# A change to a kernel

A Trainium2 kernel in raw Bass. Each change is traced through the code before it is run; then its result is given, and at the end why.

## The inputs

From the reference program:

~~~python
D_MODEL = 1024
BATCH = 1
SEQ = 1024
DEPTH = 2
DEC_BATCH = 8
DEC_SEQ = 1
PAST_LEN = 256
PAGE_SIZE = 128
N_MIXERS = 2
N_A_LAYERS = (DEPTH + 1) // 2
N_B_LAYERS = DEPTH // 2
WINDOWS = (128, 512, 2048)
DILATIONS = (1, 4, 16)
N_GROUPS = 3
A_HEADS = 8
A_HEAD_DIM = 64
A_BLOCK = 128
R_HEADS = 4
R_QK_DIM = D_MODEL // R_HEADS
R_V_DIM = 2 * R_QK_DIM
R_CHUNK = 128
FFN_HIDDEN = ((8 * D_MODEL + 3 * 256 - 1) // (3 * 256)) * 256
ROPE_THETA = 10000.0
EPS = 1e-6
kernel_name = "dilated_window_retention_hybrid_step"
_drawn_inputs = setup_inputs
def setup_inputs(seed: int = 0) -> dict:
    key = jax.random.key(seed)
    ks = jax.random.split(key, 24)
    f32 = jnp.float32
    def nrm(k, shape, scale):
        return scale * jax.random.normal(k, shape, f32)
    a_width = A_HEADS * A_HEAD_DIM
    r_in = R_HEADS * (2 * R_QK_DIM + 2 * R_V_DIM)
    return {
        "x_prompt": nrm(ks[0], (BATCH, SEQ, D_MODEL), 1.0),
        "x_sample": nrm(ks[1], (DEC_BATCH, DEC_SEQ, D_MODEL), 1.0),
        "cache_kv_g0": nrm(ks[2], (N_A_LAYERS, DEC_BATCH, min(WINDOWS[0], PAST_LEN), 2, A_HEADS, A_HEAD_DIM), 1.0),
        "cache_kv_g1": nrm(ks[3], (N_A_LAYERS, DEC_BATCH, min(WINDOWS[1], PAST_LEN), 2, A_HEADS, A_HEAD_DIM), 1.0),
        "cache_kv_g2": nrm(ks[4], (N_A_LAYERS, DEC_BATCH, min(WINDOWS[2], PAST_LEN), 2, A_HEADS, A_HEAD_DIM), 1.0),
        "state_retention": nrm(ks[5], (N_B_LAYERS, DEC_BATCH, R_HEADS, R_QK_DIM, R_V_DIM), 1.0),
        "mix_norm": 1.0 + nrm(ks[6], (DEPTH, D_MODEL), 0.1),
        "ffn_norm": 1.0 + nrm(ks[7], (DEPTH, D_MODEL), 0.1),
        "a_w_qkv": nrm(ks[8], (N_A_LAYERS, D_MODEL, N_GROUPS * 3 * a_width), D_MODEL ** -0.5),
        "a_q_norm": 1.0 + nrm(ks[9], (N_A_LAYERS, N_GROUPS, A_HEAD_DIM), 0.1),
        "a_k_norm": 1.0 + nrm(ks[10], (N_A_LAYERS, N_GROUPS, A_HEAD_DIM), 0.1),
        "a_w_o": nrm(ks[11], (N_A_LAYERS, a_width, D_MODEL), a_width ** -0.5),
        "r_w_in": nrm(ks[12], (N_B_LAYERS, D_MODEL, r_in), D_MODEL ** -0.5),
        "r_out_norm": 1.0 + nrm(ks[13], (N_B_LAYERS, R_HEADS, R_V_DIM), 0.1),
        "r_w_o": nrm(ks[14], (N_B_LAYERS, R_HEADS * R_V_DIM, D_MODEL), (R_HEADS * R_V_DIM) ** -0.5),
        "f_w_gate": nrm(ks[15], (DEPTH, D_MODEL, FFN_HIDDEN), D_MODEL ** -0.5),
        "f_w_up": nrm(ks[16], (DEPTH, D_MODEL, FFN_HIDDEN), D_MODEL ** -0.5),
        "f_w_down": nrm(ks[17], (DEPTH, FFN_HIDDEN, D_MODEL), FFN_HIDDEN ** -0.5),
    }
def setup_inputs(seed=0):
    import zlib
    import numpy as np
    out = dict(_drawn_inputs(seed))
    spreads = {}
    factors = {'a_q_norm': 2.956}
    for name, (base, spread) in spreads.items():
        noise = np.random.default_rng([zlib.crc32(name.encode()), seed]).standard_normal(out[name].shape)
        drawn = base * np.exp(spread * noise) if base else spread * noise
        out[name] = __import__('jax').numpy.asarray(drawn.astype(out[name].dtype))
    for name, factor in factors.items():
        out[name] = (out[name] * factor).astype(out[name].dtype)
    return out
~~~

## The kernel

This version passes the check below. Parts that the changes do not touch are left out, as marked.

~~~python
from contextlib import ExitStack
import concourse.bass as bass
from concourse import mybir
F32 = mybir.dt.float32
F32R = mybir.dt.float32r
ALU = mybir.AluOpType
ACT = mybir.ActivationFunctionType
AX = mybir.AxisListType
P = 128
D = 1024
KC = D // P
NS, NP = 8, 1024
T = NS + NP
TG = 3
TS = T // TG
MT = 1 + NP // P
UW = 2048
HC = UW // KC
G, H, DH = 3, 8, 64
AW = H * DH
RH, RQ, RV = 4, 256, 512
FF = 2816
FG = FF // HC
EPS = 1e-6
NB = 6
SLOTS = 3
CS = 3
RS = 4
QKV_J, WO_J, FFN_J, R1_J, RO_J = 6 * MT, 8 * TG, 12 + 8 * TG, 12 + 2 * MT + 12, 8 * TG
J_QKV = 0
J_WO = J_QKV + G * QKV_J
J_FFN0 = J_WO + WO_J
J_R1 = J_FFN0 + FG * FFN_J
J_RO = J_R1 + RH * R1_J
J_FFN1 = J_RO + RH * RO_J
U_QKV = 0
U_WO = U_QKV + 6 * G
U_FFN0 = U_WO + 3
U_R1 = U_FFN0 + 3 * FG
U_RO = U_R1 + 6 * RH
U_FFN1 = U_RO + 3 * RH
# ... lines 42 to 51 left out
def free(j, i=0, per=0):
    return i * (per // NB) + (j // NB + 1)
def drain(j, i=0, per=0):
    return i * (per // NB) + (j // NB + 2)
def tile_columns(m):
    return 0 if m == 0 else NS + P * (m - 1)
def trunk(nc, x, w, c, kv_cache, state_in, y, kv_p, kv_s, ret_p, ret_s, scratch):
    qkv_dram, acc_dram, q_dram, k_dram, v_dram, g_dram = scratch
    ctx = ExitStack()
    def sb(name, shape, dt=F32, scope=None):
        return (scope or ctx).enter_context(nc.sbuf_tensor(name, shape, dt))
    def sem(name):
        return ctx.enter_context(nc.semaphore(name))
    xT = sb("xT", [P, KC, T])
# ... lines 66 to 68 left out
    gains = sb("gains", [P, 4, KC])
    small = sb("small", [P, 2])
    epsb = small[:, 0:1]
# ... lines 72 to 82 stand in the diff
    ropeS = sb("ropeS", [P, MT, DH], scope=B)
    qkg = sb("qkg", [P, 2 * G, DH], scope=B)
    junk = sb("junk", [P, 2, HC], scope=B)
    ss = sb("ss", [P, 2, 4], scope=B)
    rq = sb("rq", [P, 2, 4], scope=B)
# ... lines 88 to 90 left out
    qs = sb("qs", [P, 4, DH], scope=B)
    ot = sb("ot", [P, NB, HC], scope=B)
    B.close()
# ... lines 94 to 106 stand in the diff
    bS = sb("bS", [P, 2, NS, H], scope=A)
    bl = sb("bl", [NS * H, 4], scope=A)
    B = ExitStack()
# ... lines 110 to 128 left out
    bV = sb("bV", [P, NS, 2, AW], scope=B2)
    B2.close()
    B.close()
    B = ExitStack()
# ... lines 133 to 140 left out
    A = ExitStack()
# ... lines 142 to 169 left out
    ps = ctx.enter_context(nc.psum_tensor("ps", [P, 8, 512], F32))
# ... lines 171 to 173 left out
    job_done = sem("job_done")
    drained = [sem(f"drained{b}") for b in range(NB)]
    x_loaded = [sem(f"x_loaded{t}") for t in range(TG)]
# ... lines 177 to 191 stand in the diff
    q_turned, k_turned, aq_ready, ak_ready = (sem(n) for n in ("q_turned", "k_turned", "aq_ready", "ak_ready"))
# ... lines 193 to 195 left out
    cb_loaded = [sem(f"cb_loaded{b}") for b in range(CS)]
# ... lines 197 to 203 stand in the diff
    r_loaded = [sem(f"r_loaded{b}") for b in range(RS)]
    k_up, kd_ready, rs_done, sT_ready, qd_ready, ro_done, up_done, st_ready = (
        sem(n) for n in ("k_up", "kd_ready", "rs_done", "sT_ready", "qd_ready", "ro_done", "up_done", "st_ready"))
    rsq_half, rsq_added = sem("rsq_half"), sem("rsq_added")
    rsq_ready, rsum_done, rroot_ready, rstep, y_ready, y_hi, y_lo = (
        sem(n) for n in ("rsq_ready", "rsum_done", "rroot_ready", "rstep", "y_ready", "y_hi", "y_lo"))
# ... lines 210 to 214 left out
    zl_step, zr_ready, zo_ready, zo_turned, zy_step, zy_hi, zy_lo = (
# ... lines 216 to 222 stand in the diff
        if n == 0:
            eng.wait_ge(x_loaded[t], 16)
            return
        if n == 1 or n == 3:
            j = (J_WO + WO_J if n == 1 else J_RO + RH * RO_J) - 1
        else:
            j = J_FFN0 + FG * FFN_J - 1 - 8 * (TG - 1 - t)
        for jj in range(j - NB + 1, j + 1):
# ... lines 231 to 242 stand in the diff
                    .then_inc(raw_loaded[s], 16)
            first = U_RO // SLOTS + 1
            mixing = U_WO // SLOTS + 1
# ... lines 246 to 250 left out
            for b in range(NS):
                k = b % 2
                pool.wait_ge(b_loaded[k], 16 * 8 * (b // 2 + 1))
# ... lines 254 to 260 stand in the diff
                load(h, 0, first)
                load(h, 1, first)
                for ch in range(8):
                    pool.wait_ge(rsq_ready, h * 8 + (ch + 1))
                    pool.tensor_tensor(rsq[:, 0:2, :], rsq[:, 0:2, :], rsq[:, 2:4, :], ALU.add).then_inc(rsq_half, 1)
# ... lines 266 to 278 stand in the diff
                sp.dma_start(xT[:, :, tok(t)], x[:, :, tok(t)]).then_inc(x_loaded[t], 16)
            with sp.Fori(0, G) as g:
# ... lines 281 to 350 left out
            for m in range(NP // P):
# ... lines 352 to 354 left out
                             acc_dram[:, m * P:(m + 1) * P, :].rearrange("g p n -> p g n")).then_inc(cb_loaded[m % CS], 16)
# ... lines 356 to 362 stand in the diff
                n = kv_p[g].shape[0]
                for s in range(2):
                    sp.dma_start(kv_p[g][:, s, :], qkv_dram[g, 1 + s, T - n:T, :]).then_inc(copied, 16)
# ... lines 366 to 369 left out
            with sp.Fori(0, RH) as h:
# ... lines 371 to 378 left out
                for u in range(2):
                    for m in range(MT):
# ... lines 381 to 384 left out
                        sp.dma_start(v_dram[bass.ds(h, 1), tile_columns(m):tile_columns(m) + rows,
                                            u * HC:(u + 1) * HC].rearrange("a t n -> (a t) n"),
                                     rw[0:rows, n % 4, 0:HC]).then_inc(rstored[n % 4], 16)
                        n += 1
                for u in range(2):
# ... lines 390 to 396 stand in the diff
                            n += 1
            for b in range(4):
                sp.wait_ge(rstored[b], 16 * (RH * 36 // 4 + 1))
            sp.wait_ge(job_done, J_RO)
            sp.dma_start(eye8[:, :, :], c["eye8"]).then_inc(table_loaded, 16)
            with sp.Fori(0, RH) as h:
# ... lines 403 to 444 left out
                sp.sem_inc(sp_gate, 1)
                sp.dma_start(ret_p[head, :, :].rearrange("a (f p) n -> (a p) f n", p=P), state[:, :, :]).then_inc(state_stored, 16)
            for t in range(TG):
# ... lines 448 to 456 stand in the diff
        @block.scalar
        def _(act):
            def cut_hi(u, jobs, i=0, per_u=0, per_j=0):
                s = u % SLOTS
                act.wait_ge(raw_loaded[s], i * (16 * (per_u // SLOTS)) + 16 * (u // SLOTS + 1))
                if jobs:
# ... lines 463 to 503 stand in the diff
                    cut_hi(U_QKV + u + 2, u * MT, g, 6, QKV_J)
                    for m in range(MT):
                        jj = u * MT + m
                        b = jj % NB
                        act.wait_ge(job_done, g * QKV_J + (jj + 1))
                        if u < 4:
                            k = jj % 2
                            bank = ps[:, b, 0:HC].rearrange("p (h d) -> p h d", h=4)
                            for h in range(4):
                                act.activation(junk[:, k, h * DH:(h + 1) * DH], bank[:, h, :], ACT.Square,
                                               accum_out=ss[:, k, h:h + 1]).then_inc(head_sq, 1)
# ... lines 515 to 527 stand in the diff
                    act.wait_ge(s_done, 2 * f)
                act.activation(aq[:, :, :], ps[:, 0, :].rearrange("p (c t) -> p c t", c=4), ACT.Copy).then_inc(aq_ready, 1)
# ... lines 530 to 570 left out
            act.activation(oH[:, :, 0:NS], ps[:, 5, 0:4 * NS].rearrange("p (c t) -> p c t", c=4), ACT.Copy).then_inc(b_oh, 1)
# ... lines 572 to 613 stand in the diff
                def y_cut(ch):
# ... lines 615 to 644 left out
                for u in range(3):
                    cut_hi(U_RO + u + 2, J_RO + (0, 9, 18)[u], h, 3, RO_J)
# ... lines 647 to 676 stand in the diff
            def unit_ready(u, i=0, per=0):
                pe.wait_ge(lo_ready[u % SLOTS], hi_ready_at(u, i, per))
                return u % SLOTS
            def tokens_stationary(s, m, b):
# ... lines 681 to 689 stand in the diff
                    s = unit_ready(u0 + a, i, per_u)
                    for t in OUT_ORDER:
                        for dl in range(len(tiles)):
# ... lines 693 to 695 left out
                            wv = [[x_[:, s, (dl * 4 + k) * P:(dl * 4 + k + 1) * P] for x_ in (wH, wL)] for k in range(4)]
                            passes(ps[:, b, 0:TS], wv, [[x_[:, k, tok(t)] for x_ in (oh, ol)] for k in range(4)])\
# ... lines 698 to 712 stand in the diff
# ... lines 713 to 781 left out
            for m in range(NP // P):
# ... lines 783 to 785 left out
                for p in range(4):
                    mm = pe.transpose(ps[:, m % 2, p * P:(p + 1) * P], cp[:, p * P:(p + 1) * P], ident[:, :])
# ... lines 788 to 794 stand in the diff
            pe.wait_ge(b_diag, 1)
            for p in range(4):
                mm = pe.matmul(ps[:, 5, p * NS:(p + 1) * NS], bA[:, p * P:(p + 1) * P], bE[:, :], start=True, stop=True)
# ... lines 798 to 813 stand in the diff
                    for d in range(KC):
                        b = bank_free(j, i, FFN_J)
                        wv = [[x_[:, s, k * D + d * P:k * D + (d + 1) * P] for x_ in (wH, wL)] for k in range(2)]
# ... lines 817 to 826 stand in the diff
                    if u in (2, 3):
                        for m in range(MT):
                            tokens_stationary(s, m, bank_free(J_R1 + jj, h, R1_J)).then_inc(job_done, 1)
# ... lines 830 to 840 stand in the diff
                    pe.wait_ge(drained[q], free(J_RO + q, h, RO_J))
# ... lines 842 to 888 left out
                def before(n):
# ... lines 890 to 893 left out
                    if n == 3:
# ... lines 895 to 897 left out
                        for e in range(4):
                            mm = pe.transpose(ps[:, 6, e * NS:(e + 1) * NS], zo[:, e * P:(e + 1) * P], ident[0:NS, 0:NS])
                        mm.then_inc(zo_turned, 1)
# ... lines 901 to 908 stand in the diff
            tt, ts, stt = dve.tensor_tensor, dve.tensor_scalar, dve.scalar_tensor_tensor
            def cut_lo(u, i=0, per_u=0):
                s = u % SLOTS
# ... lines 912 to 940 stand in the diff
                dve.sem_inc(stored[b], 16)
            for b in range(4):
                dve.sem_inc(rstored[b], 16)
            for b in range(RS):
# ... lines 945 to 953 stand in the diff
                        continue
                    for m in range(MT):
# ... lines 956 to 961 stand in the diff
                        dve.wait_ge(rope_step, steps + 1)
                        for h, done in enumerate((rope_step, rope_step, rope_step, drained[b])):
# ... lines 964 to 969 left out
                        for a in range(2):
                            tt(qs[:, :, a * 32:(a + 1) * 32], qn[:, :, (1 - a) * 32:(2 - a) * 32],
                               ropeS[:, m:m + 1, a * 32:(a + 1) * 32].broadcast_to([P, 4, 32]), ALU.mult).then_inc(rope_step, 1)
# ... lines 973 to 978 stand in the diff
# ... lines 979 to 1090 left out
            def out_drain(u0, j0, i=0, per_u=0, per_j=0):
                j = j0
                for a, tiles in enumerate(OUT_TILES):
                    cut_lo(u0 + a + 2, i, per_u)
                    for t in OUT_ORDER:
                        for d in tiles:
                            dve.wait_ge(job_done, i * per_j + (j + 1))
                            tt(xT[:, d, tok(t)], ps[:, j % NB, 0:TS], xT[:, d, tok(t)], ALU.add).then_inc(drained[j % NB], 1)
# ... lines 1099 to 1119 stand in the diff
                        if t < 2 and d == 3 and not last:
                            cut_lo(u0 + 3 + t, i, 3)
# ... lines 1122 to 1137 stand in the diff
                        steps = h * (6 * 3) + 3 * n
                        dve.wait_ge(job_done, h * R1_J + (j1 + 2))
# ... lines 1140 to 1147 left out
                        dve.wait_ge(drained[b2], drain(j1 + 1, h, R1_J))
                        dve.wait_ge(drained[b1], drain(j1, h, R1_J))
# ... lines 1150 to 1157 stand in the diff
                def y_rest(ch):
# ... lines 1159 to 1210 left out
                tt(zy[:, 1, :, :], zy[:, 0, :, :], zg[:, :, :], ALU.mult).then_inc(zy_step, 1)
                dve.wait_ge(zy_hi, h + 1)
# ... lines 1213 to 1219 stand in the diff
def weight_units(a_w_qkv, a_w_o, r_w_in, r_w_o, f_w_gate, f_w_up, f_w_down):
# ... lines 1221 to 1239 left out
    for c0 in range(0, 3 * G * AW, HC):
# ... lines 1241 to 1244 left out
        for c0 in (h * RQ, D + h * RQ, 2 * D + h * RV, 2 * D + h * RV + HC, 4 * D + h * RV, 4 * D + h * RV + HC):
# ... lines 1246 to 1334 left out
~~~

## The check

Each version is built for the chip and then run in the instruction-level simulator with its race detector on. The run must end, and the outputs must be finite and agree with the reference within bounds. A version can fail by a data race, a semaphore race, a deadlock, NaN or inf, wrong values, a read of memory that it has not written, or a refusal by the build. The simulator fills memory that was never written with NaN and refuses most reads of bytes that still belong to an earlier tile. The race detector takes semaphore waits and drains, with what follows from them, as order. Queue order serves between TensorE's matmuls and transposes, except in the row-tile case below; on another engine it does not order a compute instruction's write after an earlier compute instruction's read, whatever the distance. It also counts as data races, when nothing orders them, two engines on one PSUM bank and 32-partition quadrant, reads included; two matmuls from different row tiles of one tiling mode into one bank and quadrant; and two Pool instructions in which different Q7 cores both read or both write the same 16 partitions, the cores being counted from each operand's start partition. A wait on an engine's compute instruction covers its earlier compute instructions. Most reads of SBUF or PSUM bytes last written under another tensor's name are refused, padding included.

## Change 1, to the kernel above

~~~diff
--- before.py
+++ after.py
@@ -72,11 +72,12 @@
     eps64 = small[:, 1:2]
     ones = sb("ones", [P, P])
     ident = sb("ident", [P, P])
+    tokn = sb("tokn", [P, 4, MT])
     A = ExitStack()
     hH = sb("hH", [P, KC, T], F32R, A)
     hL = sb("hL", [P, KC, T], F32R, A)
     sq = sb("sq", [P, 4, TS], scope=A)
-    un = sb("un", [P, 4, TS], scope=A)
+    acc = sb("acc", [P, T], scope=A)
     rt = sb("rt", [P, TG, TS], scope=A)
     B = ExitStack()
     ropeC = sb("ropeC", [P, MT, DH], scope=B)
@@ -94,13 +95,14 @@
     B = ExitStack()
     hidH = sb("hidH", [P, 2, T], F32R, B)
     hidL = sb("hidL", [P, 2, T], F32R, B)
-    gs = sb("gs", [P, 3, TS], scope=B)
-    us = sb("us", [P, 2, TS], scope=B)
+    gt = sb("gt", [P, 3, TS], scope=B)
+    ur = sb("ur", [P, 3, TS], scope=B)
     B.close()
     B = ExitStack()
     cosR = sb("cosR", [P, T], scope=B)
     sinR = sb("sinR", [P, T], scope=B)
     rw = sb("rw", [P, 4, 2 * TS], scope=B)
+    un = sb("un", [P, 4, TS], scope=B)
     B.close()
     A.close()
     A = ExitStack()
@@ -177,15 +179,18 @@
     const_loaded = sem("const_loaded")
     table_loaded = sem("table_loaded")
     ones_set = sem("ones_set")
-    table_ready = sem("table_ready")
+    gains_loaded = sem("gains_loaded")
     sq_ready, sq_used, sum_done = sem("sq_ready"), sem("sq_used"), sem("sum_done")
     root_ready, recip_ready = sem("root_ready"), sem("recip_ready")
-    normed, h_hi, h_lo = sem("normed"), sem("h_hi"), sem("h_lo")
+    h_hi, h_lo = sem("h_hi"), sem("h_lo")
+    ms_done, e_ready, tok_root, tok_ready = sem("ms_done"), sem("e_ready"), sem("tok_root"), sem("tok_ready")
     head_sq, root_q = sem("head_sq"), sem("root_q")
     rope_step, rope_done = sem("rope_step"), sem("rope_done")
     stored = [sem(f"stored{b}") for b in range(NB)]
+    gs_ready, us_ready = sem("gs_ready"), sem("us_ready")
     hid_hi, hid_ready = sem("hid_hi"), sem("hid_ready")
     rrope_step, rrope_done = sem("rrope_step"), sem("rrope_done")
+    turned_scaled, gate_ready = sem("turned_scaled"), sem("gate_ready")
     rstored = [sem(f"rstored{b}") for b in range(4)]
     aqk_loaded = [sem(f"aqk_loaded{b}") for b in range(QS)]
     av_loaded = [sem(f"av_loaded{b}") for b in range(QS)]
@@ -197,7 +202,7 @@
     c_max, c_step, cm_done, cw_exp, co_ready, co_turned, o_hi, o_lo = (sem(n) for n in ("c_max", "c_step", "cm_done", "cw_exp", "co_ready", "co_turned", "o_hi", "o_lo"))
     b_loaded = [sem(f"b_loaded{b}") for b in range(2)]
     b_prod, b_red = sem("b_prod"), sem("b_red")
-    bv_loaded = [sem(f"bv_loaded{b}") for b in range(NS)]
+    bv_loaded = [sem(f"bv_loaded{b}") for b in range(NS // 2)]
     b_scored, b_turned, b_step, b_exp, b_pturned, b_masked, b_pv, b_diag, b_out, b_oh, b_ol = (
         sem(n) for n in ("b_scored", "b_turned", "b_step", "b_exp", "b_pturned", "b_masked", "b_pv",
                          "b_diag", "b_out", "b_oh", "b_ol"))
@@ -216,7 +221,6 @@
         sem(n) for n in ("zl_step", "zr_ready", "zo_ready", "zo_turned", "zy_step", "zy_hi", "zy_lo"))
     state_stored = sem("state_stored")
     copied = sem("copied")
-    y_stored = sem("y_stored")
     def hi_ready_at(u, i=0, per=0):
         return i * (per // SLOTS) + (u // SLOTS + 1)
     def norm_x_wait(eng, n, t):
@@ -231,12 +235,28 @@
             eng.wait_ge(drained[jj % NB], drain(jj))
     def tok(t):
         return slice(t * TS, (t + 1) * TS)
+    def sum_index(n, t):
+        return (n - 1) * TG + t
+    def sum_bank(n, t):
+        return 6 + sum_index(n, t) % 2
     with nc.Block() as block:
         @block.gpsimd
         def _(pool):
             for s in range(SLOTS):
-                pool.wait_ge(x_loaded[min(s, 1)], 16)
+                if s:
+                    pool.wait_ge(x_loaded[s - 1], 16)
                 pool.dma_start(raw[:, s, :], w[s]).then_inc(raw_loaded[s], 16)
+            def square_sums(n):
+                for t in range(TG):
+                    for k in range(1, KC):
+                        a = (n * TG + t) * KC + k
+                        pool.wait_ge(sq_ready, a + 1)
+                        if k == 1:
+                            pool.tensor_tensor(acc[:, tok(t)], sq[:, (a - 1) % 4, :], sq[:, a % 4, :], ALU.add).then_inc(sq_used, 2)
+                        else:
+                            pool.wait_ge(sq_used, a)
+                            pool.tensor_tensor(acc[:, tok(t)], acc[:, tok(t)], sq[:, a % 4, :], ALU.add).then_inc(sq_used, 1)
+            square_sums(0)
             def load(r, s, before=0):
                 pool.wait_ge(lo_ready[s], r + before)
                 pool.dma_start(raw[:, s, :], w[bass.ds(r * SLOTS + (before * SLOTS + s), 1)].rearrange("a p n -> (a p) n"))\
@@ -254,7 +274,16 @@
                 for tl, n in ((0, P), (1, 83)):
                     pool.tensor_tensor(bK[0:n, k, tl, :], bK[0:n, k, tl, :], bQ[0:n, k, tl, :], ALU.mult).then_inc(b_prod, 1)
             load(mixing, 2)
-            with pool.Fori(mixing + 1, first) as r:
+            square_sums(1)
+            second = U_R1 // SLOTS + 1
+            with pool.Fori(mixing + 1, second) as r:
+                for s in range(SLOTS):
+                    load(r, s)
+            load(second, 0)
+            load(second, 1)
+            square_sums(2)
+            load(second, 2)
+            with pool.Fori(second + 1, first) as r:
                 for s in range(SLOTS):
                     load(r, s)
             with pool.Fori(0, RH) as h:
@@ -266,13 +295,15 @@
                     pool.wait_ge(rsq_half, h * 8 + (ch + 1))
                     pool.tensor_tensor(rsq[:, 0, :], rsq[:, 0, :], rsq[:, 1, :], ALU.add).then_inc(rsq_added, 1)
                 load(h, 2, first)
+            square_sums(3)
             with pool.Fori(first + RH, UNITS // SLOTS) as r:
                 for s in range(SLOTS):
                     load(r, s)
         @block.sync
         def _(sp):
             sp.dma_start(xT[:, :, tok(0)], x[:, :, tok(0)]).then_inc(x_loaded[0], 16)
-            for dst, src in ((gains[:, :, :], c["gains"]), (small[:, :], c["small"]), (ident[:, :], c["ident"]),
+            sp.dma_start(gains[:, :, :], c["gains"]).then_inc(gains_loaded, 16)
+            for dst, src in ((small[:, :], c["small"]), (ident[:, :], c["ident"]),
                              (ropeC[:, :, :], c["ropeC"]), (ropeS[:, :, :], c["ropeS"]), (qkg[:, :, :], c["qkg"])):
                 sp.dma_start(dst, src).then_inc(const_loaded, 16)
             for t in range(1, TG):
@@ -356,7 +387,7 @@
                 if m >= 1:
                     for b in (range(2) if m == 1 else range(m, m + 1)):
                         for part, tl, src in cache_rows(b, 1):
-                            sp.dma_start(bV[part, b, tl, :], src).then_inc(bv_loaded[b], 16)
+                            sp.dma_start(bV[part, b, tl, :], src).then_inc(bv_loaded[b // 2], 16)
             for g in range(G):
                 sp.dma_start(kv_s[g][:, 0:kv_s[g].shape[1] - 1, :], kv_cache[g][:, 1:, :]).then_inc(copied, 16)
             for g in range(G):
@@ -390,7 +421,7 @@
                     for t in range(TG):
                         for f in range(2):
                             jj = 12 + 2 * MT + u * 6 + t * 2 + f
-                            sp.wait_ge(drained[jj % NB], drain(J_R1 + jj, h, R1_J))
+                            sp.wait_ge(gate_ready, h * 12 + (u * 6 + t * 2 + f + 1))
                             sp.sem_inc(sp_gate, 1)
                             sp.dma_start(g_dram[bass.ds(h, 1), :, 2 * u + f, tok(t)].rearrange("a p t -> (a p) t"),
                                          rw[:, n % 4, 0:TS]).then_inc(rstored[n % 4], 16)
@@ -448,9 +479,8 @@
                 last = J_FFN1 + FG * FFN_J - KC * (TG - 1 - t)
                 for jj in range(last - NB, last):
                     sp.wait_ge(drained[jj % NB], drain(jj))
-                sp.dma_start(y[:, :, tok(t)], xT[:, :, tok(t)]).then_inc(y_stored, 16)
-            sp.wait_ge(y_stored, 16 * TG)
-            sp.wait_ge(copied, 16 * (G + 4 * G))
+                sp.dma_start(y[:, :, tok(t)], xT[:, :, tok(t)]).then_inc(copied, 16)
+            sp.wait_ge(copied, 16 * (G + 4 * G + TG))
             sp.wait_ge(state_stored, 16 * (RH + 1))
             for k in range(RS):
                 sp.wait_ge(z_stored[k], 16 * (RH * NS // RS + 1))
@@ -463,41 +493,25 @@
                     act.wait_ge(job_done, i * per_j + jobs)
                 act.activation(wH[:, s, :], raw[:, s, :], ACT.Copy).then_inc(hi_ready[s], 1)
             def norm(n):
-                def squares(t, ks):
-                    if ks[0] == 0:
-                        norm_x_wait(act, n, t)
-                    for k in ks:
+                for t in range(TG):
+                    norm_x_wait(act, n, t)
+                    if n == 0 and t == 0:
+                        act.wait_ge(gains_loaded, 16)
+                    for k in range(KC):
+                        act.activation(hH[:, k, tok(t)], xT[:, k, tok(t)], ACT.Copy, scale=gains[:, n, k:k + 1]).then_inc(h_hi, 1)
+                    if n == 0 and t < 2:
+                        cut_hi(t, 0)
+                    for k in range(KC):
                         a = (n * TG + t) * KC + k
                         if a >= 4:
                             act.wait_ge(sq_used, a - 3)
                         act.activation(sq[:, a % 4, :], xT[:, k, tok(t)], ACT.Square).then_inc(sq_ready, 1)
-                def root(t):
-                    b = 6 + (n * TG + t) % 2
-                    if n == 0:
-                        act.wait_ge(const_loaded, 96)
-                    else:
-                        act.wait_ge(table_ready, n)
-                    act.wait_ge(sum_done, n * TG + t + 1)
-                    act.activation(rt[:, t, :], ps[:, b, 0:TS], ACT.Sqrt, bias=epsb, scale=1.0 / D).then_inc(root_ready, 1)
-                if n:
-                    act.wait_ge(root_ready, n * TG)
-                    act.activation(rt[:, 0, 0:1], small[:, 0:1], ACT.Sqrt).then_inc(table_ready, 1)
-                squares(0, range(KC))
-                for t in range(TG):
-                    if t + 1 < TG:
-                        squares(t + 1, range(2))
-                    root(t)
-                    if t + 1 < TG:
-                        squares(t + 1, range(2, KC))
-                    if n == 0 and t < 2:
-                        cut_hi(t, 0)
-                for t in range(1, TG):
-                    for k in range(KC):
-                        a = (n * TG + t) * KC + k
-                        act.wait_ge(normed, a + 1)
-                        act.activation(hH[:, k, tok(t)], un[:, a % 4, :], ACT.Copy).then_inc(h_hi, 1)
+            def root(n, t):
+                act.wait_ge(sum_done, sum_index(n, t) + 1)
+                act.activation(rt[:, t, :], ps[:, sum_bank(n, t), 0:TS], ACT.Sqrt, bias=epsb, scale=1.0 / D).then_inc(root_ready, 1)
             norm(0)
-            with act.Fori(0, G) as g:
+            act.wait_ge(const_loaded, 80)
+            def qkv_group(g, first):
                 for u in range(6):
                     if u == 0:
                         act.wait_ge(drained[NB - 1], free(NB - 1, g, QKV_J))
@@ -515,13 +529,22 @@
                             act.wait_ge(head_sq, g * (16 * MT) + 4 * (jj + 1))
                             if jj >= 2:
                                 act.wait_ge(rope_done, g * (4 * MT) + (jj - 1))
+                            if first and u == 0 and m % 3 == 0:
+                                act.wait_ge(e_ready, 2 * (m // 3 + 1))
                             if u < 2:
-                                act.activation(rq[:, k, :], ss[:, k, :], ACT.Sqrt, bias=eps64, scale=1.0).then_inc(root_q, 1)
+                                act.activation(rq[:, k, :], ss[:, k, :], ACT.Sqrt, bias=tokn[:, 1, m:m + 1], scale=1.0).then_inc(root_q, 1)
                             else:
-                                act.activation(rq[:, k, :], ss[:, k, :], ACT.Sqrt, bias=epsb, scale=1.0 / DH).then_inc(root_q, 1)
+                                act.activation(rq[:, k, :], ss[:, k, :], ACT.Sqrt, bias=tokn[:, 0, m:m + 1], scale=1.0 / DH).then_inc(root_q, 1)
                         else:
                             act.wait_ge(stored[b], g * (16 * (QKV_J // NB)) + 16 * (jj // NB + 1))
-                            act.activation(ot[:, b, :], ps[:, b, 0:HC], ACT.Copy).then_inc(drained[b], 1)
+                            act.activation(ot[:, b, :], ps[:, b, 0:HC], ACT.Copy, scale=tokn[:, 2, m:m + 1]).then_inc(drained[b], 1)
+                    if first and u == 0:
+                        act.activation(tokn[:, 3, :], tokn[:, 0, :], ACT.Sqrt, scale=1.0 / EPS).then_inc(tok_root, 1)
+                    if first and u == 3:
+                        act.wait_ge(tok_ready, 1)
+            qkv_group(0, True)
+            with act.Fori(1, G) as g:
+                qkv_group(g, False)
             def queries(f):
                 act.wait_ge(q_turned, f + 1)
                 if f:
@@ -572,42 +595,55 @@
             for u in range(3):
                 cut_hi(U_WO + u + 2, J_WO + (0, 9, 18)[u])
             norm(1)
-            def ffn_turn(i, j0, u0, last=False):
+            def ffn_turn(i, j0, u0, n=None, last=False):
                 cut_hi(u0 + 2, j0, i, 3, FFN_J)
+                h0 = 6 * FG * (j0 == J_FFN1)
                 for p in range(6):
-                    jg, ju = j0 + 2 * p, j0 + 2 * p + 1
-                    act.wait_ge(job_done, i * FFN_J + (jg + 1))
-                    act.wait_ge(drained[ju % NB], free(ju, i, FFN_J))
-                    act.activation(gs[:, p % 3, :], ps[:, jg % NB, 0:TS], ACT.Silu).then_inc(drained[jg % NB], 1)
+                    jg = j0 + 2 * p
+                    if n and p % 2 == 0:
+                        root(n, p // 2)
+                    act.wait_ge(drained[jg % NB], drain(jg, i, FFN_J))
+                    act.activation(gt[:, p % 3, :], gt[:, p % 3, :], ACT.Silu).then_inc(gs_ready, 1)
                 if not last:
                     cut_hi(u0 + 3, j0 + 12, i, 3, FFN_J)
                     cut_hi(u0 + 4, j0 + 12, i, 3, FFN_J)
-            with act.Fori(0, FG) as i:
+            ffn_turn(0, J_FFN0, U_FFN0, 1)
+            with act.Fori(1, FG) as i:
                 ffn_turn(i, J_FFN0, U_FFN0)
             norm(2)
-            act.wait_ge(const_loaded, 96)
-            with act.Fori(0, RH) as h:
+            def r1_head(h, first):
                 def unit_cut(u):
                     cut_hi(U_R1 + u + 2, J_R1 + (0, 6, 12, 12 + MT, 12 + 2 * MT, 18 + 2 * MT)[u], h, 6, R1_J)
                 unit_cut(0)
+                if first:
+                    for t in range(TG):
+                        root(2, t)
+                    act.wait_ge(ms_done, 4)
+                    act.activation(tokn[:, 3, :], ps[:, 6, 0:2 * MT].rearrange("p (m a) -> p m a", a=2)[:, :, 0], ACT.Sqrt, bias=epsb,
+                                   scale=1.0 / D).then_inc(tok_root, 1)
                 unit_cut(1)
                 n = 6
                 for u in range(2):
                     unit_cut(2 + u)
                     for m in range(MT):
                         jj = 12 + u * MT + m
+                        if first and u == 0 and m == 0:
+                            act.wait_ge(tok_ready, 2)
                         act.wait_ge(job_done, h * R1_J + (J_R1 + jj + 1))
                         act.wait_ge(rstored[n % 4], h * (16 * 9) + 16 * (n // 4 + 1))
-                        act.activation(rw[:, n % 4, 0:HC], ps[:, jj % NB, 0:HC], ACT.Copy).then_inc(drained[jj % NB], 1)
+                        act.activation(rw[:, n % 4, 0:HC], ps[:, jj % NB, 0:HC], ACT.Copy, scale=tokn[:, 2, m:m + 1])\
+                            .then_inc(drained[jj % NB], 1)
                         n += 1
                 for u in range(2):
                     unit_cut(4 + u)
                     for q in range(6):
                         jj = 12 + 2 * MT + u * 6 + q
-                        act.wait_ge(job_done, h * R1_J + (J_R1 + jj + 1))
-                        act.wait_ge(rstored[n % 4], h * (16 * 9) + 16 * (n // 4 + 1))
-                        act.activation(rw[:, n % 4, 0:TS], ps[:, jj % NB, 0:TS], ACT.Silu).then_inc(drained[jj % NB], 1)
+                        act.wait_ge(drained[jj % NB], drain(J_R1 + jj, h, R1_J))
+                        act.activation(rw[:, n % 4, 0:TS], rw[:, n % 4, 0:TS], ACT.Silu).then_inc(gate_ready, 1)
                         n += 1
+            r1_head(0, True)
+            with act.Fori(1, RH) as h:
+                r1_head(h, False)
             act.wait_ge(table_loaded, 16 * 8)
             with act.Fori(0, RH) as h:
                 act.wait_ge(head_loaded, h * 64 + 64)
@@ -647,30 +683,32 @@
             for k in range(RS):
                 act.wait_ge(z_stored[k], 16 * (RH * NS // RS + 1))
             act.wait_ge(state_stored, 16 * (RH + 1))
+            act.wait_ge(zy_lo, RH + 1)
             norm(3)
-            with act.Fori(0, FG - 1) as i:
+            ffn_turn(0, J_FFN1, U_FFN1, 3)
+            with act.Fori(1, FG - 1) as i:
                 ffn_turn(i, J_FFN1, U_FFN1)
             ffn_turn(FG - 1, J_FFN1, U_FFN1, last=True)
         @block.tensor
         def _(pe):
-            def norm(n):
-                for t in range(TG):
-                    b = 6 + (n * TG + t) % 2
-                    if n * TG + t >= 2:
-                        pe.wait_ge(root_ready, n * TG + t - 1)
-                    for k in range(KC):
-                        pe.wait_ge(sq_ready, (n * TG + t) * KC + k + 1)
-                        mm = pe.matmul(ps[:, b, 0:TS], ones[:, :], sq[:, ((n * TG + t) * KC + k) % 4, :],
-                                       start=(k == 0), stop=(k == KC - 1))
-                        mm.then_inc(sq_used, 1)
-                    pe.wait_ge(sq_used, (n * TG + t + 1) * KC)
-                    pe.sem_inc(sum_done, 1)
+            def sums(n, t):
+                if sum_index(n, t) >= 2:
+                    pe.wait_ge(root_ready, sum_index(n, t) - 1)
+                pe.wait_ge(sq_used, (n * TG + t + 1) * KC)
+                pe.matmul(ps[:, sum_bank(n, t), 0:TS], ones[:, :], acc[:, tok(t)], start=True, stop=True).then_inc(sum_done, 1)
+            def token_sums(ms, b):
+                for m in ms:
+                    c0 = tile_columns(m)
+                    mm = pe.matmul(ps[:, b, 2 * m:2 * m + 2], acc[:, c0:c0 + P], ones[:, 0:2], start=True, stop=True)
+                mm.then_inc(ms_done, 1)
             def bank_free(j, i=0, per=0):
                 pe.wait_ge(drained[j % NB], free(j, i, per))
                 return j % NB
-            def passes(out, lhs, rhs):
+            def passes(out, lhs, rhs, base=None):
                 n = len(lhs)
                 for k in range(n):
+                    if base is not None:
+                        pe.wait_ge(h_lo, base + k + 1)
                     for q, (a, b) in enumerate(((0, 0), (0, 1), (1, 0))):
                         mm = pe.matmul(out, lhs[k][a], rhs[k][b], start=(k == 0 and q == 0), stop=(k == n - 1 and q == 2))
                 return mm
@@ -681,9 +719,9 @@
                 c0 = tile_columns(m)
                 wv = [[x_[:, s, :].rearrange("p (k n) -> p k n", k=KC)[:, k, :] for x_ in (wH, wL)] for k in range(KC)]
                 return passes(ps[:, b, 0:HC], [[x_[:, k, c0:c0 + P] for x_ in (hH, hL)] for k in range(KC)], wv)
-            def tokens_moving(s, f, t, b):
+            def tokens_moving(s, f, t, b, base=None):
                 wv = [[x_[:, s, :].rearrange("p (k n) -> p k n", k=KC)[:, k, f * P:(f + 1) * P] for x_ in (wH, wL)] for k in range(KC)]
-                return passes(ps[:, b, 0:TS], wv, [[x_[:, k, tok(t)] for x_ in (hH, hL)] for k in range(KC)])
+                return passes(ps[:, b, 0:TS], wv, [[x_[:, k, tok(t)] for x_ in (hH, hL)] for k in range(KC)], base)
             def out_projection(u0, j0, oh, ol, i=0, per_u=0, per_j=0, before=None):
                 j = j0
                 for a, tiles in enumerate(OUT_TILES):
@@ -698,15 +736,23 @@
                                 .then_inc(job_done, 1)
                             j += 1
             pe.wait_ge(ones_set, 1)
-            norm(0)
-            with pe.Fori(0, G) as g:
+            def qkv_group(g, first):
                 for u in range(6):
                     s = unit_ready(u, g, 6)
                     for m in range(MT):
-                        if u == 0:
+                        if first and u == 0:
                             pe.wait_ge(h_lo, ((tile_columns(m) + P - 1) // TS + 1) * KC)
                         b = bank_free(u * MT + m, g, QKV_J)
                         tokens_stationary(s, m, b).then_inc(job_done, 1)
+                        if first and u == 0 and m in (4, 7, 8):
+                            t = (4, 7, 8).index(m)
+                            pe.wait_ge(sq_used, (t + 1) * KC)
+                            if t == 2:
+                                pe.wait_ge(e_ready, 2)
+                            token_sums(range(3 * t, 3 * t + 3), 6 + t % 2)
+            qkv_group(0, True)
+            with pe.Fori(1, G) as g:
+                qkv_group(g, False)
             def turn(f):
                 k = f % QS
                 pe.wait_ge(aqk_loaded[k], 32 * sum(AT_PIECES[k:f + 1:QS]))
@@ -788,7 +834,7 @@
                 mm.then_inc(co_turned, 1)
                 if m == 0:
                     pe.wait_ge(b_masked, 2)
-                pe.wait_ge(bv_loaded[m], 16 * 4)
+                pe.wait_ge(bv_loaded[m // 2], 16 * 8)
                 pe.matmul(ps[0:64, 2, :], bT[:, 0, m, :], bV[:, m, 0, :], start=(m == 0), stop=False)
                 mm = pe.matmul(ps[0:64, 2, :], bT[0:83, 1, m, :], bV[0:83, m, 1, :], start=False, stop=(m == NS - 1))
             mm.then_inc(b_pv, 1)
@@ -798,16 +844,17 @@
             mm.then_inc(b_out, 1)
             pe.wait_ge(b_ol, 1)
             out_projection(U_WO, J_WO, oH, oL)
-            norm(1)
-            def ffn_turn(i, j0, u0):
+            def ffn_turn(i, j0, u0, n=None):
                 s0, s1 = unit_ready(u0, i, 3), unit_ready(u0 + 1, i, 3)
                 j = j0
                 for t in range(TG):
-                    pe.wait_ge(h_lo, ((2 if j0 == J_FFN0 else 4) * TG - (TG - 1 - t)) * KC)
                     for f in range(2):
                         for s in (s0, s1):
-                            tokens_moving(s, f, t, bank_free(j, i, FFN_J)).then_inc(job_done, 1)
+                            tokens_moving(s, f, t, bank_free(j, i, FFN_J), (n * TG + t) * KC if n and f == 0 and s == s0 else None)\
+                                .then_inc(job_done, 1)
                             j += 1
+                    if n:
+                        sums(n, t)
                 s = unit_ready(u0 + 2, i, 3)
                 for t in range(TG):
                     pe.wait_ge(hid_ready, i * 6 + (6 * FG * (j0 == J_FFN1) + 2 * t + 2))
@@ -817,10 +864,10 @@
                         passes(ps[:, b, 0:TS], wv, [[x_[:, k, tok(t)] for x_ in (hidH, hidL)] for k in range(2)])\
                             .then_inc(job_done, 1)
                         j += 1
-            with pe.Fori(0, FG) as i:
+            ffn_turn(0, J_FFN0, U_FFN0, 1)
+            with pe.Fori(1, FG) as i:
                 ffn_turn(i, J_FFN0, U_FFN0)
-            norm(2)
-            with pe.Fori(0, RH) as h:
+            def r1_head(h, first):
                 jj = 0
                 for u in range(6):
                     s = unit_ready(U_R1 + u, h, 6)
@@ -830,11 +877,18 @@
                             jj += 1
                     else:
                         for t in range(TG):
-                            if u == 0:
-                                pe.wait_ge(h_lo, (3 * TG - (TG - 1 - t)) * KC)
                             for f in range(2):
-                                tokens_moving(s, f, t, bank_free(J_R1 + jj, h, R1_J)).then_inc(job_done, 1)
+                                tokens_moving(s, f, t, bank_free(J_R1 + jj, h, R1_J),
+                                              (2 * TG + t) * KC if first and u == 0 and f == 0 else None).then_inc(job_done, 1)
                                 jj += 1
+                                if first and jj in (4, 6, 8):
+                                    sums(2, (4, 6, 8).index(jj))
+                    if first and u == 1:
+                        pe.wait_ge(root_ready, sum_index(2, TG - 1) + 1)
+                        token_sums(range(MT), 6)
+            r1_head(0, True)
+            with pe.Fori(1, RH) as h:
+                r1_head(h, False)
             pe.wait_ge(table_loaded, 16 * 8)
             with pe.Fori(0, RH) as h:
                 for q in range(NB):
@@ -901,8 +955,8 @@
                     if n == 6:
                         pe.wait_ge(zy_lo, h + 2)
                 out_projection(U_RO, J_RO, yH, yL, h, 3, RO_J, before)
-            norm(3)
-            with pe.Fori(0, FG) as i:
+            ffn_turn(0, J_FFN1, U_FFN1, 3)
+            with pe.Fori(1, FG) as i:
                 ffn_turn(i, J_FFN1, U_FFN1)
         @block.vector
         def _(dve):
@@ -912,29 +966,18 @@
                 dve.wait_ge(hi_ready[s], hi_ready_at(u, i, per_u))
                 tt(wL[:, s, :], raw[:, s, :], wH[:, s, :], ALU.subtract).then_inc(lo_ready[s], 1)
             def norm(n):
-                def low(a):
-                    k, t = a % KC, a // KC % TG
-                    dve.wait_ge(h_hi, a + 1)
-                    tt(hL[:, k, tok(t)], un[:, a % 4, :], hH[:, k, tok(t)], ALU.subtract).then_inc(h_lo, 1)
                 for t in range(TG):
-                    dve.wait_ge(root_ready, n * TG + t + 1)
-                    dve.reciprocal(rt[:, t, :], rt[:, t, :]).then_inc(recip_ready, 1)
-                    dve.wait_ge(recip_ready, n * TG + t + 1)
                     for k in range(KC):
                         a = (n * TG + t) * KC + k
-                        if a >= 4:
-                            dve.wait_ge(h_lo, a - 3)
-                        stt(out=un[:, a % 4, :], in0=xT[:, k, tok(t)], scalar=gains[:, n, k:k + 1], in1=rt[:, t, :],
-                            op0=ALU.mult, op1=ALU.mult).then_inc(normed, 1)
-                        if t == 0:
-                            dve.wait_ge(normed, a + 1)
-                            dve.tensor_copy(hH[:, k, tok(t)], un[:, a % 4, :]).then_inc(h_hi, 1)
-                        if k >= 2:
-                            low(a - 2)
-                    low(a - 1)
-                    low(a)
+                        dve.wait_ge(h_hi, a + 1)
+                        stt(out=hL[:, k, tok(t)], in0=xT[:, k, tok(t)], scalar=gains[:, n, k:k + 1], in1=hH[:, k, tok(t)],
+                            op0=ALU.mult, op1=ALU.subtract).then_inc(h_lo, 1)
                     if n == 0 and t < 2:
                         cut_lo(t)
+            def recip(n, t):
+                dve.wait_ge(root_ready, sum_index(n, t) + 1)
+                dve.reciprocal(rt[:, t, :], rt[:, t, :]).then_inc(recip_ready, 1)
+                dve.wait_ge(recip_ready, sum_index(n, t) + 1)
             dve.memset(ones[:, :], 1.0).then_inc(ones_set, 1)
             for b in range(NB):
                 dve.sem_inc(drained[b], 1)
@@ -945,9 +988,10 @@
                 dve.sem_inc(z_stored[b], 16)
             for s_, n_ in ((acc_stored[0], 16), (acc_stored[1], 16), (y_lo, RS), (zy_lo, 1), (z_read, RS), (kd_ready, 1), (sT_ready, 1), (rrope_done, 1), (zo_ready, 1), (state_stored, 16)):
                 dve.sem_inc(s_, n_)
-            dve.wait_ge(const_loaded, 96)
+            dve.wait_ge(gains_loaded, 16)
             norm(0)
-            with dve.Fori(0, G) as g:
+            dve.wait_ge(const_loaded, 80)
+            def qkv_group(g, first):
                 for u in range(6):
                     cut_lo(u + 2, g, 6)
                     if u >= 4:
@@ -956,6 +1000,14 @@
                         jj = u * MT + m
                         b, k = jj % NB, jj % 2
                         steps = g * (7 * 4 * MT) + 7 * jj
+                        if first and u == 0 and m % 3 == 0:
+                            dve.wait_ge(ms_done, m // 3 + 1)
+                            means = ps[:, 6 + m // 3 % 2, 2 * m:2 * m + 6].rearrange("p (m a) -> p m a", a=2)[:, :, 0]
+                            for row, times in ((0, 1.0), (1, 64.0)):
+                                ts(tokn[:, row, m:m + 3], means, times * EPS / D, times * EPS * EPS, ALU.mult, ALU.add).then_inc(e_ready, 1)
+                        if first and u == 1 and m == 0:
+                            dve.wait_ge(tok_root, 1)
+                            dve.reciprocal(tokn[:, 2, :], tokn[:, 3, :]).then_inc(tok_ready, 1)
                         bank = ps[:, b, 0:HC].rearrange("p (h d) -> p h d", h=4)
                         dve.wait_ge(root_q, g * (4 * MT) + (jj + 1))
                         dve.reciprocal(ri[:, k, :], rq[:, k, :]).then_inc(rope_step, 1)
@@ -973,6 +1025,9 @@
                         dve.wait_ge(rope_step, steps + 7)
                         dve.wait_ge(stored[b], g * (16 * (QKV_J // NB)) + 16 * (jj // NB + 1))
                         tt(ot[:, b, :].rearrange("p (h d) -> p h d", h=4), qc[:, :, :], qs[:, :, :], ALU.add).then_inc(rope_done, 1)
+            qkv_group(0, True)
+            with dve.Fori(1, G) as g:
+                qkv_group(g, False)
             def keys(f):
                 dve.wait_ge(k_turned, f + 1)
                 dve.tensor_copy(ak[:, f % 2, :, :], ps[:, 1, :].rearrange("p (c t) -> p c t", c=4)).then_inc(ak_ready, 1)
@@ -1099,21 +1154,33 @@
                             j += 1
             out_drain(U_WO, J_WO)
             norm(1)
-            def ffn_turn(i, j0, u0, last=False):
+            def ffn_turn(i, j0, u0, n=None, last=False):
                 cut_lo(u0 + 2, i, 3)
                 h0 = 6 * FG * (j0 == J_FFN1)
+                def hidden(p):
+                    t, f = p // 2, p % 2
+                    ju = j0 + 2 * p + 1
+                    dve.wait_ge(drained[ju % NB], drain(ju, i, FFN_J))
+                    dve.wait_ge(gs_ready, i * 6 + (h0 + p + 1))
+                    tt(ur[:, p % 3, :], ur[:, p % 3, :], gt[:, p % 3, :], ALU.mult).then_inc(us_ready, 1)
+                    dve.wait_ge(us_ready, i * 6 + (h0 + p + 1))
+                    dve.tensor_copy(hidH[:, f, tok(t)], ur[:, p % 3, :]).then_inc(hid_hi, 1)
+                    dve.wait_ge(hid_hi, i * 6 + (h0 + p + 1))
+                    tt(hidL[:, f, tok(t)], ur[:, p % 3, :], hidH[:, f, tok(t)], ALU.subtract).then_inc(hid_ready, 1)
                 for p in range(6):
                     jg, ju = j0 + 2 * p, j0 + 2 * p + 1
-                    t, f = p // 2, p % 2
-                    dve.wait_ge(drained[jg % NB], drain(jg, i, FFN_J))
+                    t = p // 2
+                    if n and p % 2 == 0:
+                        recip(n, t)
+                    dve.wait_ge(job_done, i * FFN_J + (jg + 1))
+                    if p >= 3:
+                        dve.wait_ge(hid_ready, i * 6 + (h0 + p - 2))
+                    tt(gt[:, p % 3, :], ps[:, jg % NB, 0:TS], rt[:, t, :], ALU.mult).then_inc(drained[jg % NB], 1)
                     dve.wait_ge(job_done, i * FFN_J + (ju + 1))
-                    if p >= 2:
-                        dve.wait_ge(hid_ready, i * 6 + (h0 + p - 1))
-                    tt(us[:, p % 2, :], ps[:, ju % NB, 0:TS], gs[:, p % 3, :], ALU.mult).then_inc(drained[ju % NB], 1)
-                    dve.wait_ge(drained[ju % NB], drain(ju, i, FFN_J))
-                    dve.tensor_copy(hidH[:, f, tok(t)], us[:, p % 2, :]).then_inc(hid_hi, 1)
-                    dve.wait_ge(hid_hi, i * 6 + (h0 + p + 1))
-                    tt(hidL[:, f, tok(t)], us[:, p % 2, :], hidH[:, f, tok(t)], ALU.subtract).then_inc(hid_ready, 1)
+                    tt(ur[:, p % 3, :], ps[:, ju % NB, 0:TS], rt[:, t, :], ALU.mult).then_inc(drained[ju % NB], 1)
+                    if p:
+                        hidden(p - 1)
+                hidden(5)
                 j = j0 + 12
                 for t in range(TG):
                     for d in range(KC):
@@ -1122,16 +1189,21 @@
                         dve.wait_ge(job_done, i * FFN_J + (j + 1))
                         tt(xT[:, d, tok(t)], ps[:, j % NB, 0:TS], xT[:, d, tok(t)], ALU.add).then_inc(drained[j % NB], 1)
                         j += 1
-            with dve.Fori(0, FG) as i:
+            ffn_turn(0, J_FFN0, U_FFN0, 1)
+            with dve.Fori(1, FG) as i:
                 ffn_turn(i, J_FFN0, U_FFN0)
             norm(2)
-            dve.wait_ge(table_loaded, 16 * 7)
-            dve.wait_ge(h_lo, 3 * TG * KC)
-            with dve.Fori(0, RH) as h:
+            def r1_head(h, first):
                 n = 0
                 for u, scale in ((0, 1.0), (1, RQ ** -0.5)):
                     cut_lo(U_R1 + u + 2, h, 6)
                     for t in range(TG):
+                        if first and u == 0:
+                            recip(2, t)
+                            dve.wait_ge(table_loaded, 16 * 7)
+                            tt(cosR[:, tok(t)], cosR[:, tok(t)], rt[:, t, :], ALU.mult).then_inc(turned_scaled, 1)
+                            tt(sinR[:, tok(t)], sinR[:, tok(t)], rt[:, t, :], ALU.mult).then_inc(turned_scaled, 1)
+                            dve.wait_ge(turned_scaled, 2 * t + 2)
                         j1 = J_R1 + u * 6 + 2 * t
                         b1, b2 = j1 % NB, (j1 + 1) % NB
                         x1, x2 = ps[:, b1, 0:TS], ps[:, b2, 0:TS]
@@ -1150,8 +1222,22 @@
                         dve.wait_ge(rrope_step, steps + 3)
                         tt(rw[:, n % 4, TS:2 * TS], un[:, 2, :], un[:, 3, :], ALU.add).then_inc(rrope_done, 1)
                         n += 1
+                if first:
+                    dve.wait_ge(tok_root, 2)
+                    dve.reciprocal(tokn[:, 2, :], tokn[:, 3, :]).then_inc(tok_ready, 1)
                 for u in range(2, 6):
                     cut_lo(U_R1 + u + 2, h, 6)
+                    if u < 4:
+                        continue
+                    for q in range(6):
+                        jj = 12 + 2 * MT + (u - 4) * 6 + q
+                        n = 6 + 2 * MT + (u - 4) * 6 + q
+                        dve.wait_ge(job_done, h * R1_J + (J_R1 + jj + 1))
+                        dve.wait_ge(rstored[n % 4], h * (16 * 9) + 16 * (n // 4 + 1))
+                        tt(rw[:, n % 4, 0:TS], ps[:, jj % NB, 0:TS], rt[:, q // 2, :], ALU.mult).then_inc(drained[jj % NB], 1)
+            r1_head(0, True)
+            with dve.Fori(1, RH) as h:
+                r1_head(h, False)
             dve.wait_ge(table_loaded, 16 * 8)
             with dve.Fori(0, RH) as h:
                 dve.wait_ge(head_loaded, h * 64 + 64)
@@ -1213,7 +1299,8 @@
                 tt(yL[:, :, 0:NS], zy[:, 1, :, :], yH[:, :, 0:NS], ALU.subtract).then_inc(zy_lo, 1)
                 out_drain(U_RO, J_RO, h, 3, RO_J)
             norm(3)
-            with dve.Fori(0, FG - 1) as i:
+            ffn_turn(0, J_FFN1, U_FFN1, 3)
+            with dve.Fori(1, FG - 1) as i:
                 ffn_turn(i, J_FFN1, U_FFN1)
             ffn_turn(FG - 1, J_FFN1, U_FFN1, last=True)
     ctx.close()
~~~

### Trace

1. Hunks in order.
- Allocation: `tokn` [P,4,9] joins the outer scope. `acc` [P,T] takes `un`'s place in A. `gt`/`ur` [P,3,TS] replace `gs`/`us`. `un` moves to the cosR scope.
- Semaphores: `gains_loaded`, `ms_done`, `e_ready`, `tok_root`, `tok_ready`, `gs_ready`, `us_ready`, `turned_scaled` and `gate_ready` are added. `table_ready`, `normed` and `y_stored` go, and `bv_loaded` halves.
- Pool: `square_sums(n)` adds squares into `acc`, and the load loops are split at `second`.
- sync: gains get their own semaphore, bV loads share one per pair, the gate store waits on `gate_ready`, and y stores count on `copied`.
- scalar: the norm writes unnormalised `hH`, `root` is separate, V is scaled by `tokn[:,2]`, and Silu works in place.
- tensor: `sums`, `token_sums`, `base` waits in `passes`, peeled first trips.
- vector: `hL` by `stt`, `recip`, `tokn` rows, `hidden`, cosR/sinR scaling, gate drains.

2. Space. TS=344. Above `acc`/`un` the old peak was un 5504 + hid set (16512+4128+2752=23392) = 28896. The new peak is acc 4128 + hid set (16512+4128+4128=24768) = 28896. The cosR set is now 4128+4128+11008+5504=24768, also equal. Only `tokn`, 144 bytes, is net growth. Semaphores: +9 named, −3, −4, so +2; the full total cannot be formed from the printed lines.

3. Aliases in B. `un` spans 19264..24768 and meets `gt` (16512..20640) and `ur` (20640..24768). Could rope writes race with the last `hidden(5)`? `hidL` increments `hid_ready`, PE waits on it before the down jobs, and DVE waits on their `job_done`. Closed. This also replaces the removed `h_lo` wait, since `un` no longer feeds `hL`.

4. `square_sums`. At n=0, t=0: k=1 needs `sq_ready`≥2, and `sq_used` goes to 2; k=2 waits `sq_used`≥2; k=7 leaves 8. ACT before writing a=4 waits `sq_used`≥1, met at 2, when slots 0 and 1 have been read. At a=8 it waits ≥5, after add 4. At a=12 the slot's old user is a=8 (k=0), the wait is ≥9, met by the jump to 10. All counts agree. Overwriting `acc` for n=1 needs PE's old reads finished: `sq_ready` follows ACT's `norm_x_wait` on drained banks, hence DVE's `job_done` waits. Closed.

5. Pool loads. `mixing`=7, U_R1=54, `second`=19, U_RO=78, `first`=27. Rounds 8..18, then 19, then 20..26 cover 8..26 as before. Can the sums block a needed load? `load(19,0)` and `load(19,1)` need units 54 and 55 cut, which happens in the last FFN0 turn. Unit 59 needs unit 56, cut after norm(2). Before norm(3), unit 92 needs unit 89, cut in the last `out_drain`. `load(7,2)` needs unit 20, also cut before norm(1). No cycle.

6. Norm writes. ACT writes `hH` after draining the earlier jobs; DVE waits `h_hi` and so sees its own `xT` writes ordered too. The scale is a [P,1] operand, which the Trainium skill's ScalarE page allows on an ACTIVATE. For n=0 both engines wait `gains_loaded`. Five constants remain, 5·16=80, matching both waits. PE's `ident` follows from `drained`, incremented behind ACT's wait on 80.

7. QKV first group, possible deadlock: DVE at m=0 waits `ms_done`≥1, which PE gives after job 4. Jobs 0..4 use fresh banks. DVE then drains 0,1,2; PE takes 6 (bank 0) and 7 (bank 1) and gives `ms_done`=2. DVE m=3 proceeds; job 8 needs bank 2, drained. The third sum needs `e_ready`≥2, set at m=0. No cycle.

8. Columns. m=2 ends at 264≤344, m=5 at 648≤688, m=8 at 1032, so the `sq_used` waits 8, 16, 24 suffice. Banks are 6,7,6; DVE reads `6 + m // 3 % 2`, the same, and `e_ready`≥2 orders its bank 6 read before the rewrite. Each matmul is its own start/stop group, so cleared written bits cost nothing (the Trainium skill's PSUM page: only bits are cleared, not data).

9. Values. Head norm of r·q equals q/sqrt(mean q² + eps/r²), with eps/r² = EPS·sum/D + EPS²; row 1 is 64 times that, for scale 1.0. Row 3 is sqrt(row0/EPS)=sqrt(ms+eps), and its reciprocal scales V. ACT waits `tok_ready`≥1 after u=3, before V at u=4. DVE's reciprocal waits `tok_root`. Correct.

10. `bv_loaded[m // 2]`≥128: each b brings 4 DMAs, two b's 8, so the wait is the full count. PE at m=2 now needs sync's m=3 loads. The cb waits there are left out; with CS=3 that slot was last used at m=0, whose work PE has passed. Nothing printed forms a cycle.

11. FFN first turn. PE does jobs 0..3, `sums(1,0)`, 4..7, `sums(1,1)`. Jobs 6,7 need banks 0,1, drained at p=0 after `recip(1,0)`, which needs only the first sum. `sums(1,2)`, index 2, bank 6, waits `root_ready`≥1. At p=3 DVE waits `hid_ready`≥h0+1, i.e. `hidden(0)`, before rewriting `gt[0]` and `ur[0]`. `hidden` waits `drained`, `gs_ready`, `us_ready` and `hid_hi` for each dependence. Across turns, h0=66 for FFN1 continues all counters. Both gate and up are multiplied by `rt`. The last turn i=10 is the same.

12. R1 first head. `sums(2,0..2)` come after job counts 4, 6, 8, indices 3,4,5, banks 7,6,7. Index 5 waits `root_ready`≥4, given by `root(2,0)`. DVE t=1 needs the sum after job count 6; t=2 the one after 8, and jobs 6,7 need only jobs 0,1 drained. ACT then waits `ms_done`≥4 before `unit_cut(1)`. PE's jobs 6..11 need only DVE's u=0 drains and unit 55, already cut. `token_sums` on bank 6 waits `root_ready`≥6, so ACT's reading is over. No cycle.

13. R1 remainder. cosR/sinR scaling is waited by `turned_scaled`≥2t+2 and serves q and k in every head. V waits `tok_ready`≥2. Gate: n=24..35, `rstored` value n//4+1, 9 per slot per head; DVE writes `rw`, ACT waits `drained`, then `gate_ready` h·12+index matches sync's wait. Final `rstored` waits put all `rt` reads before retention loads reuse A.

14. Retention to FFN1. ACT waits z and state stores, `zy_lo`≥RH+1=5 (1 initial + 4 heads), then drained banks, before writing `hH`. The bank 6 sum, index 6, sits behind `sq_used`, hence behind those waits. `copied` is awaited at 16·(5G+TG), its whole total; `y_stored` is fully replaced.

15. Weighing. No printed line leaves an access unordered or a count off. The riskiest new access is PE's third `token_sums` into bank 6 beside DVE's reads, closed by `pe.wait_ge(e_ready, 2)`. Next is the ACT wait on `ms_done`≥4 ahead of `unit_cut(1)`, closed in step 12. Remaining doubt lies in lines left out: other users of `un`, the semaphore total, the memory under `acc` in the other scopes. The forecast is a pass.

Verdict before the run: it passes the check (chance of passing: 80 in 100).

### Result

The version passed the check.

## Why change 1 passed

A near version failed with a data race:

~~~text
RaceCondition: Single-core race (core 0)
READ(ur) without proper synchronization with prior op WRITE(ur) which is DVE instruction #1494, but this READ is only synchronized with DVE instructions through #1493.
Prior Instruction I-16368 : DVE TensorTensor wait:S[job_done]>=188 out=[dt.float32@ur_set:[[1032, 128], [1, 344]]] in=[dt.float32@ps_set+512:[[4096, 128], [1, 344]], dt.float32@rt_set:[[1032, 128], [1, 344]]] op=AluOpType.mult  update:S[drained1]++1
[cut]
~~~

From that version to this one:

~~~diff
--- before.py
+++ after.py
@@ -1160,4 +1160,6 @@
                 def hidden(p):
                     t, f = p // 2, p % 2
+                    ju = j0 + 2 * p + 1
+                    dve.wait_ge(drained[ju % NB], drain(ju, i, FFN_J))
                     dve.wait_ge(gs_ready, i * 6 + (h0 + p + 1))
                     tt(ur[:, p % 3, :], ur[:, p % 3, :], gt[:, p % 3, :], ALU.mult).then_inc(us_ready, 1)
@@ -1179,5 +1181,4 @@
                     if p:
                         hidden(p - 1)
-                dve.wait_ge(drained[ju % NB], drain(ju, i, FFN_J))
                 hidden(5)
                 j = j0 + 12
~~~

`hidden(p)` multiplies `ur[:, p % 3, :]` in place, and its vector-engine input was written by an earlier vector-engine `tt` from PSUM. By the stated check, semaphore waits and drains, with what follows from them, count as order on this engine, and the message applies that to a read after a write.

The line that keeps it right is `dve.wait_ge(drained[ju % NB], drain(ju, i, FFN_J))` inside `hidden`. That semaphore is the one the `ur` write itself increments.

The near version had this wait only once, before `hidden(5)`. Its message fits p = 0: J_FFN0 = 186, `ju` = 187, so `job_done` >= 188, bank 1 (offset 512), `drained1`. The reader is likely the product in `hidden(0)`, called at p = 1. The only wait there was `gs_ready` >= 1. ACT's Silu had waited on the `gt` drain of job 186, the write just before. That explains "only synchronized with DVE instructions through #1493", with the `ur` write as #1494. With the wait restored, `drain(187)` = 33 covers it.

On the chip, not run: the Trainium skill's VectorE page says DRAIN does not make a same-engine read-after-write safe, but that one intervening op removed the stale read in its measurement. Two ops stand between here, so harm is unclear.

The trace in hindsight. The forecast was right. Step 11 decided it: "`hidden` waits `drained`, `gs_ready`, `us_ready` and `hid_hi` for each dependence" includes the wait whose absence failed the near version. It did not say that `gs_ready` alone covers only the `gt` write, and step 15 ranked the third `token_sums` as riskiest instead.



Step 10 (cb waits) and step 14 (the whole `copied` total) leaned partly on left-out lines. The pass settles, for the checker, step 15's doubts: other users of `un`, the semaphore total and the memory under `acc`.

To carry over. When a fused PSUM read is split into a write to SBUF and a later in-place product on the same engine, check for each trip that a wait reaches the increment of that write or of a later compute instruction of that engine, or that an explicit drain stands between; a wait reached through another engine may cover only the instruction before it.
